# Blended second MLP of the last layer: PSUM lifetime of two of the seven sub-products, and the eviction counts around it

A Trainium2 kernel in raw Bass, reviewed for correctness before it was run.

## The reference

~~~python
import math
import jax, jax.numpy as jnp
from jax import lax
import numpy as np
D_MODEL = 2048
BATCH = 1
SEQ = 256
DEPTH = 2
N_EVEN = (DEPTH + 1) // 2
N_ODD = DEPTH // 2
HEAD_DIM = 128
FOX_HEADS = (D_MODEL // 2) // HEAD_DIM
RET_HEADS = (D_MODEL // 2) // HEAD_DIM
FOX_WIDTH = FOX_HEADS * HEAD_DIM
RET_WIDTH = RET_HEADS * HEAD_DIM
Q_BLOCK = 128
RET_CHUNK = 128
S5_WIDTH = D_MODEL // 2
S5_GROUP = 16
S5_GROUPS = S5_WIDTH // S5_GROUP
S5_STATE = 64
CONV_WIDTH = D_MODEL // 2
CONV_K = 3
MEM_LEN = 256
XA_HEADS = 4
XA_HEAD_DIM = 128
XA_WIDTH = XA_HEADS * XA_HEAD_DIM
D_FF = 4 * D_MODEL
EVEN_IN = 3 * FOX_WIDTH + FOX_HEADS + 4 * RET_WIDTH
ODD_IN = S5_WIDTH + 3 * CONV_WIDTH
MIX_OUT = FOX_WIDTH + RET_WIDTH
EPS = 1e-6
ROPE_BASE = 10000.0
kernel_name = 'hybrid_fox_retnet_s5_shortconv_trunk'
F32 = jnp.float32
def rmsnorm(x, g):
    xf = x.astype(F32)
    y = xf * lax.rsqrt(jnp.mean(xf * xf, axis=-1, keepdims=True) + EPS)
    return (y * g.astype(F32)).astype(x.dtype)
def to_heads(t, n_heads):
    b, l, _ = t.shape
    return t.reshape(b, l, n_heads, -1).transpose(0, 2, 1, 3)
def fox_attention(q, k, v, f_logit):
    b, h, l, d = q.shape
    nq = l // Q_BLOCK
    c = jnp.cumsum(jax.nn.log_sigmoid(f_logit.astype(F32)), axis=1).transpose(0, 2, 1)
    qb = q.reshape(b, h, nq, Q_BLOCK, d).transpose(2, 0, 1, 3, 4)
    cb = c.reshape(b, h, nq, Q_BLOCK).transpose(2, 0, 1, 3)
    kpos = jnp.arange(l)
    scale = d ** -0.5
    def block(args):
        qi, ci, i = args
        s = jnp.einsum('bhqd,bhkd->bhqk', qi, k, preferred_element_type=F32) * scale
        s = s + ci[..., None] - c[:, :, None, :]
        qpos = i * Q_BLOCK + jnp.arange(Q_BLOCK)
        s = jnp.where(qpos[:, None] >= kpos[None, :], s, -jnp.inf)
        p = jax.nn.softmax(s, axis=-1)
        return jnp.einsum('bhqk,bhkd->bhqd', p.astype(v.dtype), v)
    o = lax.map(block, (qb, cb, jnp.arange(nq)))
    return o.transpose(1, 0, 3, 2, 4).reshape(b, l, h * d)
def rotary(t):
    d = t.shape[-1]
    l = t.shape[2]
    half = d // 2
    inv = ROPE_BASE ** (-jnp.arange(half, dtype=F32) / half)
    ang = jnp.arange(l, dtype=F32)[:, None] * inv[None, :]
    cos, sin = jnp.cos(ang), jnp.sin(ang)
    t1 = t[..., :half].astype(F32)
    t2 = t[..., half:].astype(F32)
    return jnp.concatenate([t1 * cos - t2 * sin, t1 * sin + t2 * cos], axis=-1).astype(t.dtype)
def retention(q, k, v):
    b, h, l, d = q.shape
    cs = RET_CHUNK
    n = l // cs
    q = rotary(q)
    k = rotary(k) * (d ** -0.5)
    log_g = jnp.log1p(-jnp.exp2(-5.0 - jnp.arange(h, dtype=F32)))
    pos = jnp.arange(cs, dtype=F32)
    diff = pos[:, None] - pos[None, :]
    dmask = jnp.where(diff >= 0, jnp.exp(log_g[:, None, None] * jnp.maximum(diff, 0.0)), 0.0)
    zeta = jnp.exp(log_g[:, None] * (cs - 1 - pos)[None, :])
    xi = jnp.exp(log_g[:, None] * (pos + 1)[None, :])
    g_chunk = jnp.exp(log_g * cs)
    qc = q.reshape(b, h, n, cs, d)
    kc = k.reshape(b, h, n, cs, d)
    vc = v.reshape(b, h, n, cs, d)
    s = jnp.einsum('bhnid,bhnjd->bhnij', qc, kc, preferred_element_type=F32) * dmask[None, :, None]
    o_intra = jnp.einsum('bhnij,bhnje->bhnie', s, vc.astype(F32))
    kv = jnp.einsum('bhnjd,hj,bhnje->nbhde', kc.astype(F32), zeta, vc.astype(F32))
    def step(r, kv_n):
        return g_chunk[None, :, None, None] * r + kv_n, r
    _, r_prev = lax.scan(step, jnp.zeros_like(kv[0]), kv)
    o_cross = jnp.einsum('bhnid,nbhde->bhnie', qc.astype(F32), r_prev) * xi[None, :, None, :, None]
    o = (o_intra + o_cross).reshape(b, h, l, d)
    mu = jnp.mean(o, axis=-1, keepdims=True)
    var = jnp.mean(jnp.square(o - mu), axis=-1, keepdims=True)
    o = (o - mu) * lax.rsqrt(var + EPS)
    return o.transpose(0, 2, 1, 3).reshape(b, l, h * d)
def s5_mixer(u, a_re, a_im, b_re, b_im, c_re, c_im, d_skip, log_step, w_glu):
    bsz, l, _ = u.shape
    uf = u.astype(F32).reshape(bsz, l, S5_GROUPS, S5_GROUP)
    lam = lax.complex(jnp.minimum(a_re.astype(F32), -1e-4), a_im.astype(F32))
    step = jnp.exp(log_step.astype(F32))
    a_bar = jnp.exp(lam * step)
    b_bar = ((a_bar - 1.0) / lam)[..., None] * lax.complex(b_re.astype(F32), b_im.astype(F32))
    bu = jnp.einsum('blgc,gpc->blgp', uf.astype(jnp.complex64), b_bar)
    a_seq = jnp.broadcast_to(a_bar, (l,) + a_bar.shape)
    def combine(e1, e2):
        a1, b1 = e1
        a2, b2 = e2
        return a1 * a2, a2 * b1 + b2
    states = jax.vmap(lambda bu_b: lax.associative_scan(combine, (a_seq, bu_b), axis=0)[1])(bu)
    c_mat = lax.complex(c_re.astype(F32), c_im.astype(F32))
    y = jnp.einsum('blgp,gcp->blgc', states, c_mat).real + d_skip.astype(F32) * uf
    y = y.reshape(bsz, l, S5_WIDTH)
    g = jax.nn.gelu(y)
    return (g * jax.nn.sigmoid(g @ w_glu.astype(F32))).astype(u.dtype)
def short_conv_mixer(h, gate_b, gate_c, conv_w):
    z = gate_c * h
    rhs = conv_w[:, None, :].astype(z.dtype)
    y = lax.conv_general_dilated(z, rhs, window_strides=(1,), padding=[(CONV_K - 1, 0)],
                                 dimension_numbers=('NWC', 'WIO', 'NWC'),
                                 feature_group_count=z.shape[-1])
    return gate_b * y
def even_mixer(xn, w_in, b_forget, w_out):
    proj = xn @ w_in
    cuts = [FOX_WIDTH, 2 * FOX_WIDTH, 3 * FOX_WIDTH, 3 * FOX_WIDTH + FOX_HEADS,
            3 * FOX_WIDTH + FOX_HEADS + RET_WIDTH, 3 * FOX_WIDTH + FOX_HEADS + 2 * RET_WIDTH,
            3 * FOX_WIDTH + FOX_HEADS + 3 * RET_WIDTH]
    fq, fk, fv, ff, rq, rk, rv, rg = jnp.split(proj, cuts, axis=-1)
    fox = fox_attention(to_heads(fq, FOX_HEADS), to_heads(fk, FOX_HEADS), to_heads(fv, FOX_HEADS), ff + b_forget)
    ret = retention(to_heads(rq, RET_HEADS), to_heads(rk, RET_HEADS), to_heads(rv, RET_HEADS))
    ret = (jax.nn.silu(rg.astype(F32)) * ret).astype(xn.dtype)
    return jnp.concatenate([fox.astype(xn.dtype), ret], axis=-1) @ w_out
def odd_mixer(xn, w_in, a_re, a_im, b_re, b_im, c_re, c_im, d_skip, log_step, w_glu, conv_w, w_out):
    proj = xn @ w_in
    cuts = [S5_WIDTH, S5_WIDTH + CONV_WIDTH, S5_WIDTH + 2 * CONV_WIDTH]
    u, h, gb, gc = jnp.split(proj, cuts, axis=-1)
    ssm = s5_mixer(u, a_re, a_im, b_re, b_im, c_re, c_im, d_skip, log_step, w_glu)
    conv = short_conv_mixer(h, gb, gc, conv_w).astype(xn.dtype)
    return jnp.concatenate([ssm, conv], axis=-1) @ w_out
def cross_attention(xn, memn, wq, wkv, wo):
    b, l, _ = xn.shape
    m = memn.shape[1]
    q = (xn @ wq).reshape(b, l, XA_HEADS, XA_HEAD_DIM)
    k, v = jnp.split(memn @ wkv, 2, axis=-1)
    k = k.reshape(b, m, XA_HEADS, XA_HEAD_DIM)
    v = v.reshape(b, m, XA_HEADS, XA_HEAD_DIM)
    s = jnp.einsum('blhd,bmhd->bhlm', q, k, preferred_element_type=F32) * (XA_HEAD_DIM ** -0.5)
    p = jax.nn.softmax(s, axis=-1)
    o = jnp.einsum('bhlm,bmhd->blhd', p.astype(v.dtype), v).reshape(b, l, XA_WIDTH)
    return o @ wo
def sq_relu_mlp(xn, w1, w2):
    return jnp.square(jax.nn.relu(xn @ w1)) @ w2
def setup_inputs(seed: int = 0) -> dict:
    key = jax.random.key(seed)
    ks = jax.random.split(key, 32)
    def nrm(k, shape, scale):
        return jax.random.normal(k, shape, F32) * scale
    def gain(k, shape):
        return 1.0 + 0.05 * jax.random.normal(k, shape, F32)
    n_idx = jnp.arange(S5_STATE, dtype=F32)
    a_im0 = jnp.broadcast_to(math.pi * n_idx, (N_ODD, S5_GROUPS, S5_STATE))
    return {
        'x': nrm(ks[0], (BATCH, SEQ, D_MODEL), 1.0),
        'mem': nrm(ks[1], (BATCH, MEM_LEN, D_MODEL), 1.0),
        'norm_mix': gain(ks[2], (DEPTH, D_MODEL)),
        'norm_xattn': gain(ks[3], (DEPTH, D_MODEL)),
        'norm_mlp': gain(ks[4], (DEPTH, D_MODEL)),
        'norm_mem': gain(ks[5], (D_MODEL,)),
        'norm_final': gain(ks[6], (D_MODEL,)),
        'ab_w_in': nrm(ks[7], (N_EVEN, D_MODEL, EVEN_IN), D_MODEL ** -0.5),
        'ab_b_forget': 3.0 + 0.1 * jax.random.normal(ks[8], (N_EVEN, FOX_HEADS), F32),
        'ab_w_out': nrm(ks[9], (N_EVEN, MIX_OUT, D_MODEL), MIX_OUT ** -0.5),
        'cd_w_in': nrm(ks[10], (N_ODD, D_MODEL, ODD_IN), D_MODEL ** -0.5),
        's5_a_re': -0.5 + 0.01 * jax.random.normal(ks[11], (N_ODD, S5_GROUPS, S5_STATE), F32),
        's5_a_im': a_im0 + 0.01 * jax.random.normal(ks[12], (N_ODD, S5_GROUPS, S5_STATE), F32),
        's5_b_re': nrm(ks[13], (N_ODD, S5_GROUPS, S5_STATE, S5_GROUP), (2 * S5_GROUP) ** -0.5),
        's5_b_im': nrm(ks[14], (N_ODD, S5_GROUPS, S5_STATE, S5_GROUP), (2 * S5_GROUP) ** -0.5),
        's5_c_re': nrm(ks[15], (N_ODD, S5_GROUPS, S5_GROUP, S5_STATE), (2 * S5_STATE) ** -0.5),
        's5_c_im': nrm(ks[16], (N_ODD, S5_GROUPS, S5_GROUP, S5_STATE), (2 * S5_STATE) ** -0.5),
        's5_d': nrm(ks[17], (N_ODD, S5_GROUPS, S5_GROUP), 1.0),
        's5_log_step': jax.random.uniform(ks[18], (N_ODD, S5_GROUPS, S5_STATE), F32,
                                          minval=math.log(1e-3), maxval=math.log(1e-1)),
        's5_w_glu': nrm(ks[19], (N_ODD, S5_WIDTH, S5_WIDTH), S5_WIDTH ** -0.5),
        'conv_w': nrm(ks[20], (N_ODD, CONV_K, CONV_WIDTH), CONV_K ** -0.5),
        'cd_w_out': nrm(ks[21], (N_ODD, MIX_OUT, D_MODEL), MIX_OUT ** -0.5),
        'xa_wq': nrm(ks[22], (DEPTH, D_MODEL, XA_WIDTH), D_MODEL ** -0.5),
        'xa_wkv': nrm(ks[23], (DEPTH, D_MODEL, 2 * XA_WIDTH), D_MODEL ** -0.5),
        'xa_wo': nrm(ks[24], (DEPTH, XA_WIDTH, D_MODEL), XA_WIDTH ** -0.5),
        'mlp_w1': nrm(ks[25], (DEPTH, D_MODEL, D_FF), D_MODEL ** -0.5),
        'mlp_w2': nrm(ks[26], (DEPTH, D_FF, D_MODEL), D_FF ** -0.5),
    }
def reference(x, mem, norm_mix, norm_xattn, norm_mlp, norm_mem, norm_final,
              ab_w_in, ab_b_forget, ab_w_out, cd_w_in,
              s5_a_re, s5_a_im, s5_b_re, s5_b_im, s5_c_re, s5_c_im, s5_d, s5_log_step, s5_w_glu,
              conv_w, cd_w_out, xa_wq, xa_wkv, xa_wo, mlp_w1, mlp_w2):
    memn = rmsnorm(mem, norm_mem)
    h = x
    for layer in range(DEPTH):
        xn = rmsnorm(h, norm_mix[layer])
        if layer % 2 == 0:
            e = layer // 2
            mix = even_mixer(xn, ab_w_in[e], ab_b_forget[e], ab_w_out[e])
        else:
            o = layer // 2
            mix = odd_mixer(xn, cd_w_in[o], s5_a_re[o], s5_a_im[o], s5_b_re[o], s5_b_im[o],
                            s5_c_re[o], s5_c_im[o], s5_d[o], s5_log_step[o], s5_w_glu[o],
                            conv_w[o], cd_w_out[o])
        h = h + mix.astype(h.dtype)
        xa = cross_attention(rmsnorm(h, norm_xattn[layer]), memn, xa_wq[layer], xa_wkv[layer], xa_wo[layer])
        h = h + xa.astype(h.dtype)
        ff = sq_relu_mlp(rmsnorm(h, norm_mlp[layer]), mlp_w1[layer], mlp_w2[layer])
        h = h + ff.astype(h.dtype)
    return rmsnorm(h, norm_final)
_drawn_inputs = setup_inputs
def setup_inputs(seed=0):
    import zlib
    import numpy as np
    out = dict(_drawn_inputs(seed))
    spreads = {}
    factors = {'norm_xattn': 8.0,
     'norm_mem': 5.629,
     'ab_b_forget': 23.907,
     's5_a_re': 64.0,
     's5_a_im': 47.704,
     's5_b_re': 64.0,
     's5_b_im': 64.0,
     's5_c_re': 64.0,
     's5_c_im': 64.0,
     's5_log_step': 56.36}
    for name, (base, spread) in spreads.items():
        noise = np.random.default_rng([zlib.crc32(name.encode()), seed]).standard_normal(out[name].shape)
        drawn = base * np.exp(spread * noise) if base else spread * noise
        out[name] = __import__('jax').numpy.asarray(drawn.astype(out[name].dtype))
    for name, factor in factors.items():
        out[name] = (out[name] * factor).astype(out[name].dtype)
    return out
~~~

## The kernel before

This version passed the check below.

Parts that the change does not touch are left out, as marked.

~~~python
from contextlib import ExitStack
import concourse.bass as bass
import numpy as np
from concourse import mybir
F32 = mybir.dt.float32
F32R = mybir.dt.float32r
BF16 = mybir.dt.bfloat16
I32 = mybir.dt.int32
ACT = mybir.ActivationFunctionType
ALU = mybir.AluOpType
AX = mybir.AxisListType
P = 128
D = 2048
L = 256
TOK = L // P
NB = 512
BLOCKS = D // NB
FF = 4 * D
EPS = 1e-6
HD = 128
HALVES = 8
RING = 4
CHUNK = 1024
CHUNKS = FF // CHUNK
G, GC, ST = 64, 16, 64
Q = G // 2
T8 = 8
J = L // T8
GW = T8 * GC
NEG = -1.0e30
MIX, XAT, MLP, MEM = 0, 32, 64, 96
class Place:
    def __init__(self):
        self.n, self.reg, self.rates = {}, None, {}
    def at(self, what, plus=0, by=1):
        v = (self.n.get(what, 0) + plus) // by
        if self.reg is None or not self.rates.get(what):
            return v
        return self.reg * (self.rates[what] // by) + v
# ... lines 40 to 62 left out
Q_ORDER = [(0, 0), (1, 0), (2, 0), (0, 1), (1, 1), (2, 1), (3, 0), (3, 1)]
Q_DONE = [Q_ORDER.index((hh, 1)) + 1 for hh in range(4)]
UNIT_BLOCKS = {"full": 1, "wide": 1, "pair": 2, "seq": 2, "mixed": 4, "heads": 2, "query": 2}
STEP_RATES = {"half": 32, "unit": 4, "block": 8, "hid": 4}
S_BEHIND = {(0, 5): (("p6", 0),), (0, 7): (("p6", 1),),
            (1, 1): (("p5", 0), ("p5", 1)), (1, 3): (("p4", 0), ("p4", 1)),
            (1, 5): (("p7", 0), ("p7", 1)), (1, 7): (("p3", 0), ("p3", 1)),
            (2, 1): (("p1", 0),), (2, 3): (("p1", 1),), (2, 5): (("p2", 0),), (2, 7): (("p2", 1),)}
S_SLOT = {"p1": 0, "p5": 0, "p7": 1, "p2": 2, "p4": 2, "p6": 3, "p3": 3}
S_KT = {"p1": (0, 0), "p2": (4, 0), "p4": (4, 1), "p6": (8, 0), "p7": (8, 1), "p3": (12, 0), "p5": (12, 1)}
# ... lines 73 to 84 left out
PLACE_OF, CHUNK_HALVES = half_places()
FIRST_HALVES = 2 * HALVES + CHUNK_HALVES - PLACE_OF[2, 0]
def trunk(nc, x, mem, norm_final, ab_w_in, ab_b_forget,
# ... lines 88 to 90 left out
    with ctx:
        def sb(name, shape, dt=F32):
            return ctx.enter_context(nc.sbuf_tensor(name, shape, dt))
        def sem(name):
            return ctx.enter_context(nc.semaphore(name))
# ... lines 96 to 116 left out
        A_SIZE = 11200
# ... lines 118 to 168 left out
        YB, Y_FIRST = 4, 12
        CB = J // T8
        SCAN_STEPS = T8 - 1 + 2 * (CB - 1)
        UT0 = view(0, 2112, "p (r q j) -> p r q j", r=2, q=Q)
        UT = UT0[:, :, :, 1:J + 1]
        S = view(2112, 2048, "p (r j q) -> p r j q", r=2, q=Q)
# ... lines 175 to 201 left out
        acc = ctx.enter_context(nc.psum_tensor("acc", [P, 4, NB], F32))
        tp = ctx.enter_context(nc.psum_tensor("tp", [P, 2, NB], F32))
        at = ctx.enter_context(nc.psum_tensor("at", [P, 2, NB], F32))
        fp_d = nc.dram_tensor("fp_d", [T8, Q, 2, P], F32, kind="Internal").ap()
        et_d = nc.dram_tensor("et_d", [P, Q, 2, GW], F32, kind="Internal").ap()
        ca_d = nc.dram_tensor("ca_d", [2, P, Q, GW], F32, kind="Internal").ap()
        k_d = nc.dram_tensor("k_d", [GC, G, 240], F32, kind="Internal").ap()
        u_d = nc.dram_tensor("u_d", [2, Q * GC, L], F32, kind="Internal").ap()
        r_d = nc.dram_tensor("r_d", [1, L], F32, kind="Internal").ap()
        kv_d = nc.dram_tensor("kv_d", [2, P, 1024], F32, kind="Internal").ap()
        t_d = nc.dram_tensor("t_d", [P, G, GW], F32, kind="Internal").ap()
        c_d = nc.dram_tensor("c_d", [8, L], F32, kind="Internal").ap()
        y_d = nc.dram_tensor("y_d", [2, L, Q * GC], F32, kind="Internal").ap()
# ... lines 215 to 274 left out
        s_in = [sem(f"s_in{n}") for n in range(4)]
        t_sum, form_sum, form_hi, form_ready, s_free = (sem(n) for n in (
            "t_sum", "form_sum", "form_hi", "form_ready", "s_free"))
        par_of = {n: i for i, n in enumerate((
            "lre", "lim", "ls", "step", "k", "r", "e", "mag", "th", "ph", "sin", "cos",
            "t1", "t2", "t3", "t4"))}
        E_UNITS = [("rq", 0), ("rk", 0), ("rv", 0), ("rg", 0), ("rq", 1), ("rk", 1), ("rv", 1),
                   ("rg", 1), ("fq", 0), ("fk", 0), ("fv", 0), ("fq", 1), ("fk", 1), ("fv", 1)]
        FW = 1024
        E_COL = {"fq": 0, "fk": FW, "fv": 2 * FW, "rq": 3 * FW + 8, "rk": 4 * FW + 8,
                 "rv": 5 * FW + 8, "rg": 6 * FW + 8}
        O_UNITS = [("u", 0), ("u", 1), ("h", 0), ("gc", 0), ("gb", 0), ("h", 1), ("gc", 1), ("gb", 1)]
        O_KIND = ["wide", "heads"] + 6 * ["full"]
        O_COL = {"u": 0, "h": 1024, "gb": 2048, "gc": 3072}
        OUT_ORDER = (2, 3, 0, 1)
        TAB_CHUNKS = (3, 4, 5, 6)
        FACTOR_T, STORE_T = 4, 16
        DVE_T = [32 + 6 * k - 2 for k in range(16)]
        CHUNK_T = [32 + 6 * k + 1 for k in range(16)]
        SIN_T = 29
        X8_T, SCAN_T, Y_T = 25, 39, 53
        SWAP_T = (49, 51, 52)
        SCALE = float(HD) ** -0.5
# ... lines 298 to 303 left out
        OB = 4 + 14 + 4 + 2 + 4 + 8 * CHUNKS - 1
        BLEND_AT = HALVES * (4 + 14 + 4 + 2 + 4 * CHUNKS + 8 + 2 + 1 + 2 + 2)
        BLEND_END = BLEND_AT + FIRST_HALVES + (CHUNKS - 2) * CHUNK_HALVES + PLACE_OF[2, 0]
# ... lines 307 to 335 left out
        def _(sp):
            p = Place()
            p.n = {"half": 0, "unit": 0}
            def slab(i, src, first=False):
                if not first:
                    sp.wait_ge(lo_ready, p.at("half", 2 * i + 2 - 8))
                sp.dma_start(raw[:, i], src.rearrange("(k p) n -> p k n", p=P)).then_inc(raw_landed[i], 16)
            def load(kind, w, cols, order=(0, 1, 2, 3), row0=0, first=False, hook=None, freed=None):
                for i in range(RING):
                    if freed is not None:
                        sp.wait_ge(lo_ready, p.at("half", freed[i]))
                        first = True
# ... lines 348 to 354 left out
                    if kind == "heads":
                        if not first:
                            sp.wait_ge(lo_ready, p.at("half", 2 * i + 2 - 8))
                        sp.dma_start(raw[:, i].rearrange("p a (b n) -> p (a b) n", b=2),
# ... lines 359 to 365 left out
                    if kind == "mixed" and i < 2:
                        if not first:
                            sp.wait_ge(lo_ready, p.at("half", 2 * i + 2 - 8))
                        for b in range(2):
# ... lines 370 to 501 left out
            def mlp_blend():
# ... lines 503 to 507 left out
                def own_loads(row0, again):
                    def hook(i):
                        if i == 0:
                            if again is None:
                                sp.wait_ge(half_used, BLEND_AT)
                            else:
                                sp.wait_ge(lo_ready, p.at("half", PLACE_OF["p5", 1] + 1))
                            s_load(0, row0, 0)
                        if i == 1:
                            if again is not None:
                                sp.wait_ge(t_sum, p.at("s", 1) * 8)
                                s_load(3, again + NB, 1)
                                sp.wait_ge(lo_ready, p.at("half", PLACE_OF["p4", 1] + 1))
                            s_load(2, row0 + NB, 0)
                        if i == 2:
                            if again is not None:
                                sp.wait_ge(lo_ready, p.at("half", PLACE_OF["p7", 1] + 1))
                            s_load(1, row0, 1)
                        if i == 3:
                            if again is not None:
                                sp.wait_ge(lo_ready, p.at("half", PLACE_OF["p3", 1] + 1))
                            s_load(3, row0 + NB, 1)
                    return hook
# ... lines 531 to 561 left out
        def _(pe):
# ... lines 563 to 565 left out
            def first_unit(src, tok, after):
                hi, lo = src
                for i, (blk, kt0, opens, closes) in enumerate(plan("full")):
                    w = i % RING
                    parts = [(acc[:, 2 * blk + t, :], kk, slice(t * P, (t + 1) * P))
# ... lines 571 to 573 left out
                    for a, kk, c in parts:
                        pe.matmul(a, hi[:, kt0 + kk, c], whi[:, w, kk], start=opens and kk == 0, stop=False)
                    for kk in range(2):
                        wait_tp_read(pe, tok.pop(kt0 + kk))
# ... lines 578 to 587 left out
            def unit(kind, src, tok, after=None, order=(0, 1, 2, 3), kbase=0):
                hi, lo = src
                for i, (blk, kt0, opens, closes) in enumerate(plan(kind, order, kbase)):
                    par = (p.n["block"] + blk) % 2
                    if opens and p.n["block"] + blk >= 2:
                        pe.wait_ge(acc_free[par], p.at("block", blk, by=2))
                    pe.wait_ge(lo_ready, p.at("half", i + 1))
                    w = (p.n["half"] + i) % RING
                    for kk in range(2):
                        if kt0 + kk in tok:
                            wait_tp_read(pe, tok.pop(kt0 + kk))
                        for t in range(TOK):
                            a = acc[:, 2 * par + t, :]
                            xh, xl = (s[:, kt0 + kk, t * P:(t + 1) * P] for s in (hi, lo))
                            pe.matmul(a, xh, whi[:, w, kk], start=opens and kk == 0, stop=False)
                            pe.matmul(a, xh, wlo[:, w, kk], start=False, stop=False)
                            last = pe.matmul(a, xl, whi[:, w, kk], start=False, stop=closes and kk == 1)
# ... lines 605 to 610 left out
            def final_pair(tok):
                hi, lo = yt
                steps = plan("pair")
                def half(i, t):
                    blk, kt0, opens, closes = steps[i]
                    par = (p.n["block"] + blk) % 2
                    for kk in range(2):
                        a = acc[:, 2 * par + t, :]
                        xh, xl = (s[:, kt0 + kk, t * P:(t + 1) * P] for s in (hi, lo))
                        w = (p.n["half"] + i) % RING
                        pe.matmul(a, xh, whi[:, w, kk], start=opens and kk == 0, stop=False)
                        pe.matmul(a, xh, wlo[:, w, kk], start=False, stop=False)
                        last = pe.matmul(a, xl, whi[:, w, kk], start=False, stop=closes and kk == 1)
# ... lines 624 to 650 left out
            def transpose_block(src, tok=None, kt0=0):
                tokens = []
                for b in range(2):
# ... lines 654 to 659 left out
                    tokens.append(token)
                    if tok is not None:
                        tok[kt0 + 2 * b] = tok[kt0 + 2 * b + 1] = token
                return tokens
# ... lines 664 to 924 left out
            def wide_unit(tok, after):
                n0, par_ = p.n["at"], p.n["block"] % 2
                banks = [at[:, (n0 + d) % 2, :] for d in range(2)] + [acc[:, 2 * par_ + d, :] for d in range(2)]
                for i in range(HALVES):
# ... lines 929 to 933 left out
                    for hh, o in enumerate(banks):
# ... lines 935 to 939 left out
                        narrow_first = i > 0 and hh % 2 == 1
                        for narrow in (narrow_first, not narrow_first):
                            closes = i == 7 and narrow != narrow_first
                            for kk in range(2):
# ... lines 944 to 958 left out
            def hidden_unit(tok, after, paired=True):
# ... lines 960 to 977 left out
                def narrow(i):
                    pe.wait_ge(lo_ready, p.at("half", i + 1))
                    for kk in range(8):
                        last = pe.matmul(head(i)[:, 0:L], split_weights(wlo, "heads", i)[:, kk, :],
                                         x2[:, 0, 8 * (i // 4) + kk, :],
                                         start=False, stop=i >= 4 and not narrow_first(i) and kk == 7)
                    return last
                for i in range(0, HALVES, 2):
# ... lines 986 to 1083 left out
                if prev and prev[0] == "gb" and i == 1:
                    wait_freed(pe, p, 1)
                    transpose_block(onat, y_tok, 8 + 4 * prev[1])
            def odd_after(o, i):
                if o == 0:
                    after_pairs(i)
                conv_steps(o, i)
                s5_steps(8 * o + i)
            wide_unit(x_tok, lambda i: odd_after(0, i))
            hidden_unit(x_tok, lambda i: odd_after(1, i))
            for o in range(2, 8):
                unit("full", xt, x_tok, lambda i, o=o: odd_after(o, i))
            def conv_out(i):
                odd_after(9, i)
                if i in (4, 5):
                    b = i - 4
                    pe.wait_ge(ge_ready, b + 1)
                    transpose_block(yy[:, :, b * NB:(b + 1) * NB], x_tok, 4 * b)
            def gated(b):
                pe.wait_ge(ssm_ready, b + 1)
                transpose_block(sg[:, :, b * NB:(b + 1) * NB], y_tok, 4 * b)
            unit("pair", yt, y_tok, lambda i: odd_after(8, i), kbase=8)
            unit("pair", yt, y_tok, conv_out, kbase=8)
            unit("seq", xt, x_tok, lambda i: gated(0) if i == 6 else None)
            unit("pair", yt, y_tok, lambda i: gated(1) if i == 1 else None)
            def last_out(i):
                if i == 0:
                    h_block(0, 2)
                if i == 2:
                    h_block(1, 1)
            unit("pair", yt, y_tok, last_out)
            attention_and_out(1, lambda i: h_block(2 + i, 2 - i) if i < 2 else None)
            s_banks = {"p1": at[:, 0, :], "p6": at[:, 0, :], "p7": at[:, 0, :], "p5": at[:, 1, :], "p3": at[:, 1, :],
                       "p2": tp[:, 0, :], "p4": tp[:, 1, :]}
            def s_half(name, j, first=False):
                kt, t = S_KT[name]
                o, w = s_banks[name], p.n["half"] % RING
                if j == 0:
                    if name == "p1" and not first:
                        pe.wait_ge(s_free, p.at("s") * 7 - 1)
                    elif name == "p6":
                        pe.wait_ge(form_ready, p.at("s") * 2 + 1)
                        pe.wait_ge(s_free, p.at("s") * 7 + 1)
                    elif name == "p5":
                        pe.wait_ge(form_ready, p.at("s") * 2 + 2)
                    elif name == "p7":
                        pe.wait_ge(s_free, p.at("s") * 7 + 3)
                    elif name == "p3":
                        pe.wait_ge(s_free, p.at("s") * 7 + 4)
                pe.wait_ge(lo_ready, p.at("half", 1))
                opens, joins = name in ("p1", "p2", "p4", "p5"), name in ("p6", "p7", "p3")
                for kk in range(2):
                    xh, xl = (v[:, kt + 2 * j + kk, t * P:(t + 1) * P] for v in yt)
                    pe.matmul(o, xh, whi[:, w, kk], start=opens and j == 0 and kk == 0, stop=False,
                              skip_group_check=joins)
                    pe.matmul(o, xh, wlo[:, w, kk], start=False, stop=False, skip_group_check=joins)
                    last = pe.matmul(o, xl, whi[:, w, kk], start=False, stop=j == 1 and kk == 1,
                                     skip_group_check=joins)
                last.then_inc(half_used, 1)
                p.bump("half")
            def hidden_blend(u):
                b0 = p.n["block"]
                def head(i):
                    return acc[:, 2 * ((b0 + i % 4 // 2) % 2) + i % 2, :]
                def wide(i):
                    if i in (0, 2):
                        pe.wait_ge(acc_free[(b0 + i // 2) % 2], p.at("block", i // 2, by=2))
                    pe.wait_ge(hi_ready, p.at("half", i % 2 + 1))
                    for kk in range(8):
                        last = pe.matmul(head(i).rearrange("p (a n) -> p a n", a=2),
                                         split_weights(whi, "heads", p.n["half"] + i % 2)[:, kk, :],
                                         x2[:, :, 8 * (i // 4) + kk, :],
                                         start=i < 4 and kk == 0, stop=i >= 6 and kk == 7)
                    return last
                def narrow(i):
                    pe.wait_ge(lo_ready, p.at("half", i % 2 + 1))
                    for kk in range(8):
                        last = pe.matmul(head(i)[:, 0:L], split_weights(wlo, "heads", p.n["half"] + i % 2)[:, kk, :],
                                         x2[:, 0, 8 * (i // 4) + kk, :], start=False, stop=i in (4, 5) and kk == 7)
                    return last
                for i in range(0, HALVES, 2):
                    one, two = (narrow, wide) if i == 6 else (wide, narrow)
                    one(i)
                    one(i + 1)
                    two(i).then_inc(half_used, 1)
                    two(i + 1).then_inc(half_used, 1)
                    p.bump("half", 2)
                    for name, j in behind(u, i + 1):
                        s_half(name, j)
                p.bump("unit")
                p.bump("block", 2)
            def pair_blend(tok, first=False):
                for i, (blk, kt0, opens, closes) in enumerate(plan("pair")):
                    par, w = (p.n["block"] + blk) % 2, p.n["half"] % RING
                    if opens:
                        pe.wait_ge(acc_free[par], p.at("block", blk, by=2))
                    pe.wait_ge(lo_ready, p.at("half", 1))
                    for kk in range(2):
                        if kt0 + kk in tok:
                            wait_tp_read(pe, tok.pop(kt0 + kk))
                        for t in range(TOK):
                            a = acc[:, 2 * par + t, :]
                            xh, xl = (v[:, kt0 + kk, t * P:(t + 1) * P] for v in yt)
                            pe.matmul(a, xh, whi[:, w, kk], start=opens and kk == 0, stop=False)
                            pe.matmul(a, xh, wlo[:, w, kk], start=False, stop=False)
                            last = pe.matmul(a, xl, whi[:, w, kk], start=False, stop=closes and kk == 1)
# ... lines 1190 to 1220 left out
        def _(act):
# ... lines 1222 to 1229 left out
            def split(i, kind):
                if p.n["unit"] == 0 and i in (0, 2):
                    act.wait_ge(raw_second if i else raw_first, 16)
                elif i % 2 == 0 or (p.n["unit"] == 0 and i in (1, 3)):
                    loads = p.bump(f"slab{i // 2}", 2 if kind == "query" or kind == "mixed" and i < 4 else 1)
                    act.wait_ge(raw_landed[i // 2], loads * 16)
                if p.n["half"] + i >= RING or p.reg is not None:
                    act.wait_ge(half_used, p.at("half", i - RING + 1))
                act.activation(split_weights(whi, kind, p.n["half"] + i), half_weights(raw, kind, i), ACT.Copy)\
# ... lines 1239 to 1315 left out
            def s5_tables(t):
                if t - 4 == FACTOR_T:
                    at_copy(lambda bank: [(fput, bank)])
                if t - 4 not in CHUNK_T:
                    return
                k = CHUNK_T.index(t - 4)
# ... lines 1322 to 1701 left out
            def s_split(name, j):
                n = S_SLOT[name]
                if j == 0 and name in ("p1", "p2"):
                    act.wait_ge(s_in[n], p.at("s", 1) * 16)
                elif j == 0 and name == "p3":
                    act.wait_ge(s_in[n], p.at("s", 1) * 32)
                elif name == "p6":
                    act.wait_ge(t_sum, p.at("s") * 8 + 4 + 2 * j)
                elif name == "p4":
                    act.wait_ge(t_sum, p.at("s") * 8 + 7 + j)
                act.wait_ge(half_used, p.at("half", 1 - RING))
# ... lines 1713 to 1783 left out
        def _(dve):
# ... lines 1785 to 1864 left out
            def re_tables(t):
# ... lines 1866 to 1874 left out
                part = [(k, t - t0) for k, t0 in enumerate(DVE_T) if 0 <= t - t0 < 4]
                if not part:
                    return
                (k, part), = part
# ... lines 1879 to 2390 left out
            used = {}
            n_wide = p.n["at"]
            p.bump("at", 2)
            def bank_halves(bank):
                return bank.rearrange("p (a n) -> p n a", a=2)
            def wide_sums():
                for hh in range(2):
                    n = n_wide + hh
                    dve.wait_ge(at_full, n + 1)
                    dve.tensor_reduce(hid[:, hh, :], bank_halves(at[:, n % 2, :]), AX.X, ALU.add)\
                       .then_inc(at_free[n % 2], 1)
                for hh in (2, 3):
                    dve.wait_ge(*((wide_done, 3) if hh == 2 else (half_used, p.at("half"))))
                    ins = dve.tensor_reduce(hid[:, hh, :], bank_halves(acc[:, 2 * parity(p, 1) + hh % 2, :]),
                                            AX.X, ALU.add)
                ins.then_inc(acc_free[parity(p, 1)], 1)
            def head_sum(u, hh):
                dve.wait_ge(half_used, p.at("half", used[u - 1, 4 + hh] - p.n["half"]))
                par_ = parity(p, 2 - hh // 2)
                ins = dve.tensor_reduce((hid, hid2)[u - 1][:, hh, :], bank_halves(acc[:, 2 * par_ + hh % 2, :]),
                                        AX.X, ALU.add)
                if hh % 2:
                    ins.then_inc(acc_free[par_], 1)
            def head_lo(u, j):
                dve.wait_ge(hid_sq, p.at("hid", 1))
                k = 4 * (u - 1) + 2 * j
                dve.tensor_tensor(yt[1][:, k:k + 2, :], (hid, hid2)[u - 1][:, 2 * j:2 * j + 2, :],
                                  yt[0][:, k:k + 2, :].bitcast(F32), ALU.subtract).then_inc(hid_ready, 1)
                p.bump("hid")
            def s_lo(name, j):
                dve.wait_ge(hi_ready, p.at("half", 1))
                w = p.n["half"] % RING
                dve.tensor_tensor(wlo[:, w], sraw[S_SLOT[name]][:, 2 * j:2 * j + 2, :], whi[:, w].bitcast(F32),
                                  ALU.subtract).then_inc(lo_ready, 1)
                p.bump("half")
                used[name, j] = p.n["half"]
            def evict(nth, name, bank, into):
                dve.wait_ge(half_used, p.at("half", used[name, 1] - p.n["half"]))
                if nth is not None:
                    dve.wait_ge(s_free, p.at("s") * 7 + nth)
                for t, n in into:
                    hb = h[:, t, n * NB:(n + 1) * NB]
                    last = dve.scalar_tensor_tensor(out=hb, in0=bank, scalar=rstd[:, 14 if n == 2 else 15, t:t + 1],
                                                    in1=hb, op0=ALU.mult, op1=ALU.add)
                last.then_inc(s_free, 1)
            def raw_sum(o, a, j, landed=None, after=None, split=None):
                if landed is not None:
                    dve.wait_ge(*landed)
                if after is not None:
                    dve.wait_ge(t_sum, p.at("s") * 8 + after)
                if split is not None:
                    dve.wait_ge(lo_ready, p.at("half", used[split, j] - p.n["half"]))
                o, a = (sraw[n][:, 2 * j:2 * j + 2, :] for n in (o, a))
                dve.tensor_tensor(o, o, a, ALU.add).then_inc(t_sum, 1)
            def form_lo(n):
                dve.wait_ge(form_hi, p.at("s") * 2 + n + 1)
                k = 8 + 4 * n
                dve.tensor_tensor(yt[1][:, k:k + 4, :], (hid, hid2)[n][:, :, :], yt[0][:, k:k + 4, :].bitcast(F32),
                                  ALU.subtract).then_inc(form_ready, 1)
            a11, a21 = hid[:, :, 0:P], hid[:, :, P:L]
            a12, a22 = hid2[:, :, 0:P], hid2[:, :, P:L]
            formed = {}
            def mark(ins):
                steps[0] += 1
                ins.then_inc(dve_step, 1)
                p.bump("step")
                return p.n["step"]
            def marked(v):
                dve.wait_ge(dve_step, p.at("step", v - p.n["step"]))
            def plain_lo(u, i):
                kind = "pair" if u == 2 else "heads"
                dve.wait_ge(hi_ready, p.at("half", 1))
                n = p.n["half"]
                dve.tensor_tensor(split_weights(wlo, kind, n), half_weights(raw, kind, i),
                                  split_weights(whi, kind, n).bitcast(F32), ALU.subtract).then_inc(lo_ready, 1)
                p.bump("half")
                used[u, i] = p.n["half"]
            def up_first():
                plain_lo(0, 0)
                add_block(0, 2, used[2, 5] - p.n["half"], 14)
                marked(formed["s2"])
                dve.scalar_tensor_tensor(out=a12, in0=a12, scalar=-1.0, in1=a11, op0=ALU.mult,
                                         op1=ALU.subtract).then_inc(form_sum, 1)
                plain_lo(0, 1)
                add_block(1, 1, used[2, 7] - p.n["half"], 14)
                raw_sum(0, 1, 1, split="p1")
                plain_lo(0, 2)
                raw_sum(1, 3, 0, (s_in[3], p.at("s") * 32 + 16), after=1)
                raw_sum(3, 0, 0, after=3)
                plain_lo(0, 3)
                form_lo(0)
                plain_lo(0, 4)
                raw_sum(1, 3, 1, after=2)
                plain_lo(0, 5)
                raw_sum(3, 0, 1, after=5)
                s_lo("p6", 0)
                evict(1, "p2", tp[:, 0, :], ((0, 2),))
                plain_lo(0, 6)
                plain_lo(0, 7)
                s_lo("p6", 1)
                p.bump("unit")
                p.bump("block", 2)
            def up_second():
                plain_lo(1, 0)
                dve.wait_ge(form_ready, p.at("s") * 2 + 1)
                head_sum(1, 0)
                head_sum(1, 1)
                plain_lo(1, 1)
                head_sum(1, 2)
                head_sum(1, 3)
                form_lo(1)
                s_lo("p5", 0)
                s_lo("p5", 1)
                raw_sum(2, 3, 0, after=4, split="p2")
                plain_lo(1, 2)
                evict(2, "p6", at[:, 0, :], ((0, 3),))
                plain_lo(1, 3)
                head_lo(1, 0)
                raw_sum(2, 3, 1, after=6, split="p2")
                s_lo("p4", 0)
                s_lo("p4", 1)
                plain_lo(1, 4)
                plain_lo(1, 5)
                head_lo(1, 1)
                evict(3, "p5", at[:, 1, :], ((1, 3),))
                s_lo("p7", 0)
                s_lo("p7", 1)
                plain_lo(1, 6)
                evict(4, "p4", tp[:, 1, :], ((1, 2),))
                plain_lo(1, 7)
                s_lo("p3", 0)
                s_lo("p3", 1)
                p.bump("unit")
                p.bump("block", 2)
            def down(first=False, final=False):
                plain_lo(2, 0)
                if not first:
                    dve.wait_ge(form_ready, p.at("s") * 2)
                head_sum(2, 0)
                head_sum(2, 1)
                plain_lo(2, 1)
                head_sum(2, 2)
                head_sum(2, 3)
                if not final:
                    s_lo("p1", 0)
                if not first:
                    evict(-2, "p7", at[:, 0, :], ((1, 2), (1, 3)))
                plain_lo(2, 2)
                plain_lo(2, 3)
                head_lo(2, 0)
                if not final:
                    s_lo("p1", 1)
                if not first:
                    evict(-1, "p3", at[:, 1, :], ((0, 3),))
                plain_lo(2, 4)
                plain_lo(2, 5)
                head_lo(2, 1)
                if not final:
                    s_lo("p2", 0)
                plain_lo(2, 6)
                if not final:
                    dve.wait_ge(hid_ready, p.at("hid"))
                    formed["s1"] = mark(dve.tensor_tensor(a22, a22, a21, ALU.subtract))
                    marked(formed["s1"])
                    formed["s3"] = mark(dve.tensor_tensor(a21, a11, a21, ALU.subtract))
                plain_lo(2, 7)
                if not final:
                    evict(None if first else 0, "p1", at[:, 0, :], ((0, 2),))
                    marked(formed["s3"])
                    formed["s2"] = mark(dve.scalar_tensor_tensor(out=a11, in0=a11, scalar=-1.0, in1=a22,
                                                                 op0=ALU.mult, op1=ALU.subtract))
                    s_lo("p2", 1)
                    raw_sum(0, 1, 0, (s_in[1], p.at("s", 1) * 16), split="p1")
                p.bump("unit")
                p.bump("block", 2)
            def wide_slots(i):
                if i == 1:
                    lo_parts(xt, 4, MLP + 16)
                pair_slots(i, MLP + 16)
                if i == 6:
                    mean_square(6)
                if i == 7:
                    rms(6, root_count(6))
                    dve.wait_ge(rstd_ready, 7)
                    link(dve.tensor_tensor(rstd[:, 14, :], rstd[:, 6, :], rstd[:, 6, :], ALU.mult))
                    link(dve.tensor_scalar(rstd[:, 15, :], rstd[:, 14, :], -1.0, None, ALU.mult))
            def first_heads(i):
                if i == 1:
                    wide_sums()
                if i in (3, 5):
                    head_lo(1, i // 2 - 1)
            def last_pair(i):
                if i == 1:
                    add_block(0, 2, -2, 14)
                if i == 2:
                    add_block(1, 1, 0, 14)
            unit("wide", wide_slots)
            unit("heads", first_heads)
            used.update({(1, i): p.n["half"] - HALVES + i + 1 for i in range(HALVES)})
            p.n["s"], p.n["step"] = 0, steps[0]
            down(first=True)
            for _ in range(CHUNKS - 2):
                up_first()
                up_second()
                p.bump("s")
                down()
            up_first()
            up_second()
            down(final=True)
            unit("pair", last_pair)
            dve.wait_ge(cst["gf"], 16)
            for t in range(TOK):
                for n in (2, 3):
                    dve.wait_ge(*((half_used, p.at("half", 2 * n - 6)) if t else (tail_done, n - 1)))
                    par_ = parity(p, 4 - n)
                    hb = h[:, t, n * NB:(n + 1) * NB]
                    dve.scalar_tensor_tensor(out=hb, in0=acc[:, 2 * par_ + t, :], scalar=rstd[:, 14, t:t + 1], in1=hb,
                                             op0=ALU.mult, op1=ALU.add).then_inc(tail_add, 1)
                dve.wait_ge(ssq_ready, 4 * 7 + 2)
                dve.wait_ge(tail_sq, 2 * t + 2)
                link(dve.tensor_reduce(nrm[:, 2, t:t + 1], ssq[:, t, :], AX.X, ALU.add))
                dve.tensor_scalar(nrm[:, 0, t:t + 1], nrm[:, 2, t:t + 1], 1.0 / D, EPS, ALU.mult, ALU.add)\
                   .then_inc(var_ready, 1)
                inverse_root(rstd[:, 7, t:t + 1], 1, root_count(7) + t, t).then_inc(rstd_ready, 1)
                dve.wait_ge(rstd_ready, 8 + t)
                dve.scalar_tensor_tensor(out=fin[:, t, D // 2:D], in0=h[:, t, D // 2:D], scalar=rstd[:, 7, t:t + 1],
                                         in1=gfin[:, D // 2:D], op0=ALU.mult, op1=ALU.mult).then_inc(fin_ready, 1)
        @block.gpsimd
        def _(pool):
            steps = [0]
            def link(ins):
                steps[0] += 1
                ins.then_inc(pool_step, 1)
                pool.wait_ge(pool_step, steps[0])
            def tt(o, a, b, op):
                link(pool.tensor_tensor(o, a, b, op))
            def ts(o, a, s1, s2, op0, op1=None):
                if s2 is None:
                    link(pool.tensor_scalar(o, a, s1, None, op0))
                else:
                    link(pool.tensor_scalar(o, a, s1, s2, op0, op1))
            def wait_block(b):
                pool.wait_ge(acc_free[b % 2], b // 2 + 1)
            pool.dma_start(trit[:, :], tri).then_inc(cst["tri"], 16)
            pool.wait_ge(ssq_ready, BLOCKS)
            pool.dma_start(wff, ab_w_in[0][:, 3 * FW:3 * FW + P].rearrange("(k p) n -> p k n", p=P))\
                .then_inc(cst["ff"], 16)
            def load_decay(g, hh):
                n = at_before_ret + 4 * g + hh - 2
                if g or hh >= 2:
                    pool.wait_ge(at_free[n % 2], n // 2 + 1)
                pool.dma_start(dec[:, hh % 2, :], decay_in[:, 4 * g + hh, :]).then_inc(dec_in[hh % 2], 16)
# ... lines 2643 to 2703 left out
            T = {n: par[:, i, :] for n, i in par_of.items()}
            X = [ptmp[:, i, :] for i in range(16)]
# ... lines 2706 to 2858 left out
_INS = ["x", "mem", "norm_final", "ab_w_in", "ab_b_forget",
# ... lines 2860 to 2883 left out
def kernel(**inputs):
# ... lines 2885 to 2892 left out
    for name, a in given.items():
        arrays[f"in_{name}"] = a
        args.append(nc.dram_tensor(f"in_{name}", a.shape, mybir.dt.from_np(a.dtype), kind="ExternalInput").ap())
    args.append(nc.dram_tensor("out_0", (1, L, D), F32, kind="ExternalOutput").ap())
# ... lines 2897 to 2900 left out
~~~

## The change

The seven-product scheme for output blocks 2 and 3 evicted every product into `h` once per chunk. Products `p2` and `p4` sit alone in the two `tp` banks and always reach `h` with the same scale. The change therefore leaves them accumulating in PSUM over all seven chunks and evicts each once, in the final `down`. This removes twelve VectorE read-modify-write passes over `h`, and the `s_free` protocol drops from seven evictions per chunk to five.

~~~diff
--- before.py
+++ after.py
@@ -1119,20 +1119,21 @@
                 kt, t = S_KT[name]
                 o, w = s_banks[name], p.n["half"] % RING
                 if j == 0:
                     if name == "p1" and not first:
-                        pe.wait_ge(s_free, p.at("s") * 7 - 1)
+                        pe.wait_ge(s_free, p.at("s") * 5 - 1)
                     elif name == "p6":
                         pe.wait_ge(form_ready, p.at("s") * 2 + 1)
-                        pe.wait_ge(s_free, p.at("s") * 7 + 1)
+                        pe.wait_ge(s_free, p.at("s") * 5 + 1)
                     elif name == "p5":
                         pe.wait_ge(form_ready, p.at("s") * 2 + 2)
                     elif name == "p7":
-                        pe.wait_ge(s_free, p.at("s") * 7 + 3)
+                        pe.wait_ge(s_free, p.at("s") * 5 + 2)
                     elif name == "p3":
-                        pe.wait_ge(s_free, p.at("s") * 7 + 4)
+                        pe.wait_ge(s_free, p.at("s") * 5 + 3)
                 pe.wait_ge(lo_ready, p.at("half", 1))
-                opens, joins = name in ("p1", "p2", "p4", "p5"), name in ("p6", "p7", "p3")
+                kept = name in ("p2", "p4") and p.at("s") > 0
+                opens, joins = name in ("p1", "p2", "p4", "p5") and not kept, name in ("p6", "p7", "p3") or kept
                 for kk in range(2):
                     xh, xl = (v[:, kt + 2 * j + kk, t * P:(t + 1) * P] for v in yt)
                     pe.matmul(o, xh, whi[:, w, kk], start=opens and j == 0 and kk == 0, stop=False,
                               skip_group_check=joins)
@@ -2426,9 +2427,9 @@
                 used[name, j] = p.n["half"]
             def evict(nth, name, bank, into):
                 dve.wait_ge(half_used, p.at("half", used[name, 1] - p.n["half"]))
                 if nth is not None:
-                    dve.wait_ge(s_free, p.at("s") * 7 + nth)
+                    dve.wait_ge(s_free, p.at("s") * 5 + nth)
                 for t, n in into:
                     hb = h[:, t, n * NB:(n + 1) * NB]
                     last = dve.scalar_tensor_tensor(out=hb, in0=bank, scalar=rstd[:, 14 if n == 2 else 15, t:t + 1],
                                                     in1=hb, op0=ALU.mult, op1=ALU.add)
@@ -2483,9 +2484,8 @@
                 raw_sum(1, 3, 1, after=2)
                 plain_lo(0, 5)
                 raw_sum(3, 0, 1, after=5)
                 s_lo("p6", 0)
-                evict(1, "p2", tp[:, 0, :], ((0, 2),))
                 plain_lo(0, 6)
                 plain_lo(0, 7)
                 s_lo("p6", 1)
                 p.bump("unit")
@@ -2502,22 +2502,21 @@
                 s_lo("p5", 0)
                 s_lo("p5", 1)
                 raw_sum(2, 3, 0, after=4, split="p2")
                 plain_lo(1, 2)
-                evict(2, "p6", at[:, 0, :], ((0, 3),))
+                evict(1, "p6", at[:, 0, :], ((0, 3),))
                 plain_lo(1, 3)
                 head_lo(1, 0)
                 raw_sum(2, 3, 1, after=6, split="p2")
                 s_lo("p4", 0)
                 s_lo("p4", 1)
                 plain_lo(1, 4)
                 plain_lo(1, 5)
                 head_lo(1, 1)
-                evict(3, "p5", at[:, 1, :], ((1, 3),))
+                evict(2, "p5", at[:, 1, :], ((1, 3),))
                 s_lo("p7", 0)
                 s_lo("p7", 1)
                 plain_lo(1, 6)
-                evict(4, "p4", tp[:, 1, :], ((1, 2),))
                 plain_lo(1, 7)
                 s_lo("p3", 0)
                 s_lo("p3", 1)
                 p.bump("unit")
@@ -2541,8 +2540,11 @@
                 if not final:
                     s_lo("p1", 1)
                 if not first:
                     evict(-1, "p3", at[:, 1, :], ((0, 3),))
+                if final:
+                    evict(0, "p2", tp[:, 0, :], ((0, 2),))
+                    evict(1, "p4", tp[:, 1, :], ((1, 2),))
                 plain_lo(2, 4)
                 plain_lo(2, 5)
                 head_lo(2, 1)
                 if not final:
@@ -2595,8 +2597,9 @@
                 p.bump("s")
                 down()
             up_first()
             up_second()
+            p.bump("s")
             down(final=True)
             unit("pair", last_pair)
             dve.wait_ge(cst["gf"], 16)
             for t in range(TOK):
~~~

## The check

The check is the build for the chip, then a run in the instruction-level simulator with its race detector on. The run must end, and the outputs must be finite and agree with the reference within bounds. The ways it can end:

A. it passes
B. a data race: two accesses to the same memory (SBUF, PSUM or DRAM) that nothing orders, a PSUM bank conflict among them
C. a semaphore race: a wait that different increments can meet, or an increment or clear that is not ordered with a wait and can change what the wait sees
D. deadlock or hang: instructions wait on each other for ever, whether the build finds the cycle, the simulator stops, or the run times out
E. NaN or inf turns up in an output or on the way
F. wrong values: finite, but they differ from the reference by more than the check allows
G. a read of memory that was never written or still holds another tile's data, or an access out of bounds
H. the build refuses the kernel: no space, an operand or instruction that the hardware rules do not allow, or a check of the builder such as low-precision accumulation
I. the chip stops the program with an error

## The review, before the run

**s_free increments against waits.** Only `evict` increments it.
- `down(first=True)` evicts p1, giving 1.
- Each of the six loop trips evicts p6, p5, p7, p3, p1, so the count is 31 after the loop.
- The tail adds p6 (32), p5 (33), p7 (34), p3 (35), p2 (36), p4 (37).

DVE waits:
- At s=0, p6 needs 1 and p5 needs 2. After the bump p7 needs 3, p3 needs 4 and p1 needs 5. Each equals the count at that moment.
- In the tail at s=6, p6 needs 31 and p5 needs 32.
- After the new `p.bump("s")`, s=7: p7 needs 33, p3 34, `evict(0, "p2", ...)` 35 and `evict(1, "p4", ...)` 36. All are met exactly, and every eviction is chained behind the previous one.

PE waits:
- p1 waits for 5s-1, which is p7 evicted from `at[:, 0]`.
- p6 waits for 5s+1 (p1 evicted), p7 for 5s+2 (p6 evicted), and p3 for 5s+3 (p5 evicted from `at[:, 1]`).
- p5 has no `s_free` wait of its own. PE already passed p6's 5s+1 wait, and p1's eviction was chained behind p3's, so the bank is free.

No visible wait keeps the factor 7.

**Extra bump in the tail.** It also changes `dve.wait_ge(form_ready, p.at("s") * 2)` to 14. Seven `up_first`/`up_second` pairs give 14 increments from `form_lo`, all issued earlier. Everything else in `down` that uses `s` is under `if not final`.

**Which trip opens the bank.** `kept` requires `p.at("s") > 0`.
- p2 first runs in the first pair at s=0 and opens with `start`. p4 first runs in the first up unit, also at s=0.
- Later p2 runs come after PE's bump. The old p1 wait, `s * 7 - 1`, only makes sense if the bump precedes the pair.
- Both products therefore open exactly once and accumulate six times.
- The DVE loop is plain Python; a hardware-loop `s` on PE is unlikely, and `STEP_RATES` has no `s` entry.

**PSUM bits.** `tp[:, 0, :]` and `tp[:, 1, :]` are each one full 2 KiB bank. The Trainium skill's PSUM page says `first_mm` clears bits over the whole bank and a later matmul without it adds where the bit is set. No other product in `s_banks` uses `tp`, and `hidden_blend` and `pair_blend` write `acc`. The kept groups pass `skip_group_check`, as p6 already does after p1's `stop`.

The least trusted place is here: a transpose into `tp` during the chunks would now destroy the sums. The hidden units arrive already transposed through `x2`. The visible DVE blend reads `tp` only in `evict`. A transpose there is unlikely, though the end of the PE body is not shown.

**Final read of tp.** `evict` waits `half_used` for `used[name, 1]`. For p2 that entry comes from the last loop `down`; for p4, from the last `up_second`. PE works in order, so this covers all seven groups. No later PE write to `tp` is visible, so there is no bank collision.

**h blocks.** p2 goes to (0,2) and p4 to (1,2). The s_free chain orders them after p1 and p7 on those blocks. The tail adds to the same blocks come a full pair unit later, behind lo_ready → PE → half_used, as p3's eviction already did.

**Orderings lost with the removed evictions.**
- `sraw[2]` reuse is guarded by `split="p2"` through `lo_ready`.
- The `wlo` ring is guarded through ACT's `half_used` wait and `hi_ready`.
- DVE's rewrite of `yt` columns 4–7 comes after `head_sum` waits on later halves.

None of these needs the removed evictions.

**Numerics.** The scale `rstd[:, 14]` is fixed before the blend, so summing first is linear and adds no fp32 rounding of concern. Signs and destinations are unchanged.

Chances: A 92, B 2, C 1, D 1, E 0.5, F 2.5, G 0.5, H 0.4, I 0.1.

Forecast: A.

## The result

The version passed the check. It also gave the right result on a Trainium2 chip.

## An earlier try

An earlier version of this change failed with a data race:

~~~text
RaceCondition: Single-core race (core 0)
READ(h) without proper synchronization with prior op WRITE(h) which is DVE instruction #1987, but this READ is only synchronized with DVE instructions through #1983.
Prior Instruction I-21819 : DVE TensorScalarPtr wait:S[s_free]>=28 out=[dt.float32@h_set+3072:[[4096, 128], [1, 512]]] in=[dt.float32@at_set:[[1024, 128], [1, 512]], dt.float32@rstd_set+29:[[32, 128], [1, 1]], dt.float32@h_set+3072:[[4096, 128], [1, 512]]] op0=AluOpType.mult reverse0=False op1=AluOpType.add reverse1=False apply_transpose=False is_tensor_scalar_addr=False is_scalar_tensor_tensor=True is_tensor_tensor_scan=False negate_second_output=False 
Current Instruction I-21835 : DVE TensorScalarPtr wait:S[s_free]>=31 out=[dt.float32@h_set+3072:[[4096, 128], [1, 512]]] in=[dt.float32@tp_set+512:[[1024, 128], [1, 512]], dt.float32@rstd_set+29:[[32, 128], [1, 1]], dt.float32@h_set+3072:[[4096, 128], [1, 512]]] op0=AluOpType.mult reverse0=False op1=AluOpType.add reverse1=False apply_transpose=False is_tensor_scalar_addr=False is_scalar_tensor_tensor=True is_tensor_tensor_scan=False negate_second_output=False  update:S[s_free]++1
~~~

From that version to this one:

~~~diff
--- before.py
+++ after.py
@@ -2592,18 +2592,19 @@
             p.n["s"], p.n["step"] = 0, steps[0]
             down(first=True)
             for _ in range(CHUNKS - 2):
                 up_first()
                 up_second()
                 p.bump("s")
                 down()
             up_first()
             up_second()
+            p.bump("s")
             down(final=True)
             unit("pair", last_pair)
             dve.wait_ge(cst["gf"], 16)
             for t in range(TOK):
                 for n in (2, 3):
                     dve.wait_ge(*((half_used, p.at("half", 2 * n - 6)) if t else (tail_done, n - 1)))
                     par_ = parity(p, 4 - n)
                     hb = h[:, t, n * NB:(n + 1) * NB]
                     dve.scalar_tensor_tensor(out=hb, in0=acc[:, 2 * par_ + t, :], scalar=rstd[:, 14, t:t + 1], in1=hb,
~~~

## Which parts matter

Each of these was run through the same check:

- the change without its part at lines 1123 to 1126 (from `pe.wait_ge(s_free, p.at("s") * 7 - 1)`) of the kernel before: deadlocked ("DeadlockException: Deadlock detected! / simulate(): machine quiescent with 18 timeline(s) still parked — deadlock: /   core 0 I-11375: parked on SemWait { wait: SyncWait { sync_type: semaphore, id: 255, ant_name: Some("s_free"), wait_mode: sem_ge_imm, wait_value: Some(6), wait_reg: None }, receive_overhead_ns: 12 }")
- the change without its part at lines 1130 to 2430 (from `pe.wait_ge(s_free, p.at("s") * 7 + 3)`) of the kernel before: deadlocked ("DeadlockException: Deadlock detected! / simulate(): machine quiescent with 7 timeline(s) still parked — deadlock: /   core 0 I-11331: parked on SemWait { wait: SyncWait { sync_type: semaphore, id: 255, ant_name: Some("s_free"), wait_mode: sem_ge_imm, wait_value: Some(4), wait_reg: None }, receive_overhead_ns: 12 }")
- the change without its part at lines 2487 to 2487 (from `evict(1, "p2", tp[:, 0, :], ((0, 2),))`) of the kernel before: failed with a data race ("PsumBankConflict: PSUM bank conflict (core 0): PE WRITE(at) and the earlier DVE READ(at) both use PSUM bank 6, partitions 0-31, and nothing orders them: the earlier instruction is DVE instruction #1546 and engine PE is only synchronized with DVE instructions through #1544. Two engines may not access one 2048-byte PSUM bank within the same 32-partition quadrant at the same time, reads included and whether or not their bytes overlap (here partitions 0-127 on DVE and 0-127 on PE): the bank is one single-ported RAM per partition and the hardware does not arb")

## Why

**The tail evictions into `h`.** This is the place the earlier try decides. In the printed code `evict` is the only writer of `s_free`:
- `down(first=True)` gives 1.
- Six loop trips (`CHUNKS - 2`) of five give 31.
- The tail's p6 and p5 bring it to 33 before `down(final=True)`.

Without the tail's `p.bump("s")`, `s` is still 6. The waits become 28 (p7), 29 (p3), 30 (p2) and 31 (p4), all already met by 33, so none of them orders one eviction of the final `down` behind another. p7 writes blocks (1,2) and (1,3) of `h`. p4 reads (1,2) shortly afterwards, at offset 2048 + 2·512 = 3072.

The race report shows this pair: a write at `h_set+3072` from `at_set` under `s_free>=28`, then a read of `h_set+3072` with `tp_set+512` under `s_free>=31`. The last loop trip's p7 also waits for 28. The p4 eviction exists only in the final `down`, however, and the two instructions lie 16 numbers apart, so the write is the final one.

With the bump the waits are 33, 34, 35 and 36. Each is met only by the eviction just before it. The version before the change had no tail bump and passed. Its final `down` had only p7 and p3 behind the loose waits, and those two write different blocks.

**PE's p1 wait.** In `down`, `s_lo("p1", 0)` stands before `evict(-2, "p7", ...)`, so p1's `lo_ready` wait does not cover p7's read of `at[:, 0]`. Only `pe.wait_ge(s_free, p.at("s") * 5 - 1)` does. For p6, p7 and p3, the eviction that frees the bank comes before their own `s_lo`, so `lo_ready` already orders them.

Leaving p2's eviction in `up_first` makes six increments per trip. At `s` = 1, p1's wait for 4 is then met by p5's eviction, before p7's. The tool reported a conflict on bank 6, which is `at[:, 0]` counting `acc` 0–3 and `tp` 4–5. PE was synchronized through #1544 and the read was #1546. That spacing fits `s_lo("p1", 0)` followed by p7's two evictions; the report names no product.

**Factor 7 kept in part.**
- *Old p1 and p6 waits.* PE reaches p1's matmuls at `s` = 1, and DVE's p1 eviction comes later in code. PE waits for 7·1−1 = 6. DVE can supply only 1 + p6, p5, p7, p3 = 5 before p1's own eviction, which needs the matmuls PE is holding back. The report shows a wait for 6. DVE's p6 eviction at `s` = 1 also waits for 6, but it follows the p1 eviction that would supply it.
- *Old p7 and p3 waits and old factor in `evict`.* PE parks at p3 with `s` = 0, waiting for 4, while the count is 3. The next eviction in DVE order is p7's, after the bump, and it waits for 7·1−2 = 5. The report shows the wait for 4.

**Opening the `tp` banks.** A wait of 6 for p1 shows that PE's `s` is 1 in the second pair, and the wait for 4 at p3 shows that it is still 0 after the first p4. `kept` is therefore false for the first p2 and p4 and true afterwards. By the Trainium skill's PSUM page, a further `start` would clear the bank's bits, and the next sum would overwrite the earlier ones. Only the last chunk's p2 and p4 would then survive, giving finite wrong values. This was not run alone: the run that dropped `kept` also kept the old p7 and p3 waits and the old factor in `evict`, and it deadlocked first.

**Not settled.** The runs do not show what the check says without `skip_group_check`, nor whether the earlier try gives a wrong number. That nothing else writes `tp` between chunks is supported by the right result, not by printed code. No timing is shown.

## On a chip

This version also gave the right result on a Trainium2 chip, so nothing about its values is left open for that run. The earlier try was not shown on a chip: the Trainium skill's VectorE page says the DRAIN between two Vector instructions does not make a read after a write safe without a semaphore, but it also reports that one intervening instruction removed the stale read in the cases measured. Several Vector instructions stand between p7's write and p4's read here, so whether a wrong number can appear there is not shown.

## The review in hindsight

The forecast was right. The deciding step was the count for the tail: "s=7: p7 needs 33, p3 34, `evict(0, "p2", ...)` 35 and `evict(1, "p4", ...)` 36. All are met exactly, and every eviction is chained behind the previous one." Together with "The s_free chain orders them after p1 and p7 on those blocks", it closes exactly the race the earlier try had.

There are three gaps. The section on the extra bump works out only its effect on `form_ready`, and its sentence "Everything else in `down` that uses `s` is under `if not final`" passes over the evictions of the final `down`, which the first section does count. It never works out the case without the bump, where waits of 28 to 31 meet a count of 33 and order none of the final evictions behind another, so the line that carries the change reads like a side effect.

The PE waits are listed as equals. Comparing the place of each `s_lo` with the eviction that frees its bank would have shown that p1 alone lacks cover from `lo_ready`.

The least trust went to a stray transpose into `tp`. The runs failed on the counts and their order instead.

The inference that PE bumps `s` before the pair, drawn from the old `s * 7 - 1`, was sound. The deadlock on a wait for 6 confirms it.

## What to carry to other kernels

When evictions are removed from a loop, recount the semaphore on both engines, because every wait that uses the per-trip factor must change with the number of increments. A factor too large can deadlock, and an increment too many can let a wait pass early and race; both happened here. Check prologue and tail too: a wait whose value earlier increments have already reached does not order the instruction behind any later increment, and it may have been harmless only until a later instruction touches the same bytes.
